# A change to a kernel

A Trainium2 kernel in Tile for eight cores. Each change is traced through the code before it is run; then its result is given, and at the end why.

## The inputs

From the reference program:

~~~python
D_MODEL = 1024
BATCH = 1
SEQ = 1024
DEPTH = 1
D_MIX = D_MODEL
N_HEADS_A = 8
HEAD_DIM_A = 64
DIL_CONFIGS = ((128, 1), (512, 4), (2048, 16))
Q_BLOCK = 128
N_HEADS_B = 8
QK_NOPE = 64
QK_ROPE = 32
V_DIM = 64
Q_LORA = 384
KV_LORA = 256
ROPE_BASE = 10000.0
D_FF = 2816
CONV_WIDTH = 3
EPS = 1e-6
NEG = -1e30
WIDTH_A = N_HEADS_A * HEAD_DIM_A
WIDTH_B = N_HEADS_B * V_DIM
IN_SIZES = (WIDTH_A, WIDTH_A, WIDTH_A, Q_LORA, KV_LORA, QK_ROPE)
D_IN = sum(IN_SIZES)
SPLIT_POINTS = tuple(int(v) for v in np.cumsum(IN_SIZES)[:-1])
kernel_name = "hybrid_dilated_swa_mla_convffn_sandwich"
_drawn_inputs = setup_float32
def setup_float32(seed: int = 0) -> dict:
    key = jax.random.key(0)
    ks = jax.random.split(key, 17)
    f32 = jnp.float32
    def gain(k, n):
        return 1.0 + 0.1 * jax.random.normal(k, (DEPTH, n), f32)
    def dense(k, fan_in, fan_out):
        return jax.random.normal(k, (DEPTH, fan_in, fan_out), f32) * fan_in ** -0.5
    return {
        "x": jax.random.normal(ks[0], (BATCH, SEQ, D_MODEL), f32),
        "norm_mix_pre": gain(ks[1], D_MODEL),
        "w_in": dense(ks[2], D_MODEL, D_IN),
        "q_lat_norm": gain(ks[3], Q_LORA),
        "w_uq": dense(ks[4], Q_LORA, N_HEADS_B * (QK_NOPE + QK_ROPE)),
        "kv_lat_norm": gain(ks[5], KV_LORA),
        "w_ukv": dense(ks[6], KV_LORA, N_HEADS_B * (QK_NOPE + V_DIM)),
        "out_norm_a": gain(ks[7], WIDTH_A),
        "out_norm_b": gain(ks[8], WIDTH_B),
        "w_o": dense(ks[9], D_MIX, D_MODEL),
        "norm_mix_post": gain(ks[10], D_MODEL),
        "norm_ffn_pre": gain(ks[11], D_MODEL),
        "w_up": dense(ks[12], D_MODEL, 2 * D_FF),
        "conv_w": jax.random.normal(ks[13], (DEPTH, CONV_WIDTH, 2 * D_FF), f32) * CONV_WIDTH ** -0.5,
        "conv_b": 0.02 * jax.random.normal(ks[14], (DEPTH, 2 * D_FF), f32),
        "w_down": dense(ks[15], D_FF, D_MODEL),
        "norm_ffn_post": gain(ks[16], D_MODEL),
    }
def setup_float32(seed=0):
    import zlib
    import numpy as np
    out = dict(_drawn_inputs(seed))
    spreads = {}
    factors = {'conv_b': 3.538}
    for name, (base, spread) in spreads.items():
        noise = np.random.default_rng([zlib.crc32(name.encode()), seed]).standard_normal(out[name].shape)
        drawn = base * np.exp(spread * noise) if base else spread * noise
        out[name] = __import__('jax').numpy.asarray(drawn.astype(out[name].dtype))
    for name, factor in factors.items():
        out[name] = (out[name] * factor).astype(out[name].dtype)
    return out
def setup_inputs():
    return {k: jnp.asarray(v).astype(jnp.bfloat16) for k, v in setup_float32(0).items()}
~~~

## The kernel

This version passes the check below. Lines that stand in the diff are not repeated here, as marked.

~~~python
import math
from contextlib import ExitStack
import ml_dtypes
import numpy as np
import concourse.bass as bass
from concourse import mybir
from concourse.libnrt import PhysicalAddress, get_dma_mask_from_physical, logical_to_physical_core_id
from concourse.kernels.custom_comms.operand import DstId, remote_transfer
BF = mybir.dt.bfloat16
F32 = mybir.dt.float32
ACT = mybir.ActivationFunctionType
ALU = mybir.AluOpType
AX = mybir.AxisListType
GROUPS = [list(range(8))]
EPS = 1e-6
# ... lines 16 to 38 stand in the diff
    ang = pos[:, None] * inv[None, :]
    c, s = np.cos(ang), np.sin(ang)
    return np.concatenate([c, c, -s, s], axis=1).astype(np.float32)
def _routes(arm):
    me = arm.logical % 8
    base = arm.logical - me
    legal = {}
    for r in range(8):
        ph = logical_to_physical_core_id(base + r, arm.node_id_4, trn_type="TRN2")
        legal[r] = (PhysicalAddress.from_phys(ph), get_dma_mask_from_physical(arm.pa.phys, ph))
    taken = 0
    plan = {}
    for r in sorted(range(8), key=lambda r: (bin(legal[r][1]).count("1"), (r - me) % 8)):
        free = legal[r][1] & ~taken
        e = [i for i in range(16) if free >> i & 1][:2]
        assert len(e) == 2
        m = (1 << e[0]) | (1 << e[1])
        taken |= m
        plan[r] = (legal[r][0], m)
    return me, plan, legal
def bc(ap, dim, n):
    a = ap.unsqueeze(dim)
    shape = list(a.shape)
    shape[dim] = n
    return a.broadcast_to(shape)
def kernel(tc, ins, outs):
    nc = tc.nc
# ... lines 66 to 74 stand in the diff
        mk[0, :, 0] = 0.0
# ... lines 76 to 96 stand in the diff
        for nm, n in (("norm_mix_pre", 8), ("q_lat_norm", 3), ("kv_lat_norm", 2), ("out_norm_a", 4), ("out_norm_b", 4), ("norm_mix_post", 8), ("norm_ffn_pre", 8)):
            G.dma_start(out=vrow[r0 : r0 + n], in_=ins[nm][0].rearrange("(t p) -> t p", p=128))
# ... lines 99 to 120 stand in the diff
        SY.dma_start(out=xh[1:2], in_=x8[bass.ds((pid + 1) % 8, 1), 0])
        hmask = main.tile([128, 2], F32, name="hmask")
        SY.dma_start(out=hmask[:], in_=t_mk[bass.ds(pid, 1)][0])
        crow = main.tile([88, 2, 128], BF, name="crow")
        cw = ins["conv_w"][0]
        for j in range(2):
            SY.dma_start(out=crow[44 * j : 44 * j + 44, 0], in_=cw[j].rearrange("(t p) -> t p", p=128))
        SY.dma_start(out=crow[0:44, 1], in_=cw[2].rearrange("(t p) -> t p", p=128))
# ... lines 129 to 189 stand in the diff
        cn = early.tile([128, 640], BF, name="cn")
        V.tensor_scalar(cn[:, 0:384], pcq[:, 0:384], st[:, 4:5], None, ALU.mult)
        A.mul(cn[:, 384:640], pckv[:, 0:256], st[:, 5:6])
        cos2, sin2 = rope[:, 0:32], rope[:, 32:64]
        kr = early.tile([128, 2, 32], F32, name="kr")
# ... lines 195 to 205 stand in the diff
                T.matmul(pq[:, b, 0:384], lhsT=cT[:, k], rhs=wuq[:, k, 384 * b : 384 * b + 384], start=k == 0, stop=k == 2)
        pkv = ps.tile([128, 2, 512], F32, name="pkv", tag="big")
        for b in range(2):
            for k in range(2):
                T.matmul(pkv[:, b], lhsT=cT[:, 3 + k], rhs=wukv[:, k, 512 * b : 512 * b + 512], start=k == 0, stop=k == 1)
        qf = early.tile([128, 8, 96], BF, name="qf")
        kf = early.tile([128, 8, 96], BF, name="kf")
        vs = early.tile([128, 8, 64], BF, name="vs")
        q4 = qf[:].rearrange("p (b h) c -> p b h c", b=2)
        k4 = kf[:].rearrange("p (b h) c -> p b h c", b=2)
        pq4 = pq[:, :, 0:384].rearrange("p b (h c) -> p b h c", c=96)
        pkv4 = pkv[:].rearrange("p b (h c) -> p b h c", c=128)
        A.mul(q4[:, :, :, 0:64], pq4[:, :, :, 0:64], SB)
        t1 = early.tile([128, 2, 2, 4, 32], F32, name="t1")
        b32 = lambda ap: bc(bc(ap, 1, 4), 1, 2)
        V.tensor_tensor(t1[:, 0], pq4[:, :, :, 64:96], b32(cos2), ALU.mult)
        V.tensor_tensor(t1[:, 1, :, :, 0:16], pq4[:, :, :, 80:96], b32(sin2[:, 0:16]), ALU.mult)
        V.tensor_tensor(t1[:, 1, :, :, 16:32], pq4[:, :, :, 64:80], b32(sin2[:, 16:32]), ALU.mult)
        V.tensor_tensor(t1[:, 0], t1[:, 0], t1[:, 1], ALU.add)
        V.tensor_scalar(q4[:, :, :, 64:96], t1[:, 0], SB, None, ALU.mult)
# ... lines 226 to 443 stand in the diff
~~~

## The check

Each version is built for the chip and then run in the instruction-level simulator with its race detector on. The run must end, and the outputs must be finite and agree with the reference within bounds. A version can fail by a data race, a semaphore race, a deadlock, NaN or inf, wrong values, a read of memory that it has not written, or a refusal by the build. The simulator fills memory that was never written with NaN and refuses most reads of bytes that still belong to an earlier tile. Tile gives a tile its slot at its first write; tiles of one tag take their slots in the order in which the code first writes them, while other ready work may be reordered; a deadlock over slots is found when the kernel is built.

## Change 1, to the kernel above

~~~diff
--- before.py
+++ after.py
@@ -16,23 +16,19 @@
 S, D = 1024, 1024
 FF = 2816
 NF = FF // 128
+NF1 = 8
 SB = 96 ** -0.5
 def input_shard_spec():
     return {}
-def _bias_tables():
+def _bias_table():
     x = np.arange(1920)[None, :]
     p = np.arange(128)[:, None]
     d = np.abs(x - 896 - p)
     mult = (d <= 64).astype(np.int64) + ((d % 4 == 0) & (d <= 256)) + (d % 16 == 0)
-    hi = np.zeros((8, 128, 1920), ml_dtypes.bfloat16)
-    lo = np.zeros((8, 128, 1920), ml_dtypes.bfloat16)
+    w = np.zeros((8, 128, 1920), np.float32)
     for h in range(8):
-        f = -(2.0 ** -(h + 1)) * d + np.log(np.maximum(mult, 1))
-        fh = f.astype(ml_dtypes.bfloat16)
-        fl = (f - fh.astype(np.float64)).astype(ml_dtypes.bfloat16)
-        hi[h] = np.where(mult > 0, fh.astype(np.float32), -1e30).astype(ml_dtypes.bfloat16)
-        lo[h] = np.where(mult > 0, fl.astype(np.float32), 0.0).astype(ml_dtypes.bfloat16)
-    return hi, lo
+        w[h] = np.where(mult > 0, -(2.0 ** -(h + 1)) * d + np.log(np.maximum(mult, 1)), -1e30)
+    return w
 def _rope_table():
     pos = np.arange(S, dtype=np.float32)
     inv = np.exp(-math.log(10000.0) * np.arange(0, 32, 2, dtype=np.float32) / 32).astype(np.float32)
@@ -66,9 +62,7 @@
     V, A, G, T, SY = nc.vector, nc.scalar, nc.gpsimd, nc.tensor, nc.sync
     es = ExitStack()
     with es:
-        hi_np, lo_np = _bias_tables()
-        t_hi = nc.inline_tensor(hi_np, name="bias_hi")
-        t_lo = nc.inline_tensor(lo_np, name="bias_lo")
+        t_w = nc.inline_tensor(_bias_table(), name="bias_tab")
         t_rope = nc.inline_tensor(_rope_table(), name="rope_tab")
         t_id = nc.inline_tensor(np.eye(128, dtype=ml_dtypes.bfloat16), name="ident_tab")
         mk = np.ones((8, 128, 2), np.float32)
@@ -76,21 +70,32 @@
         mk[7, :, 1] = 0.0
         t_mk = nc.inline_tensor(mk, name="halo_mask")
         pid = nc.sync.partition_id()
-        main = es.enter_context(tc.sbuf_pool(name="main", bufs=1))
-        work = es.enter_context(tc.sbuf_pool(name="work", bufs=2))
-        early_cm = ExitStack()
-        cc_cm = ExitStack()
-        early = early_cm.enter_context(tc.sbuf_pool(name="early", bufs=1))
+        main = es.enter_context(tc.sbuf_pool(name="main", bufs=1, side="left"))
+        attn_cm, early_cm, cc_cm, ps_cm = ExitStack(), ExitStack(), ExitStack(), ExitStack()
+        attn = attn_cm.enter_context(tc.sbuf_pool(name="attn", bufs=1, side="left"))
+        attw = attn_cm.enter_context(tc.sbuf_pool(name="attw", bufs=2, side="left"))
+        early = early_cm.enter_context(tc.sbuf_pool(name="early", bufs=1, side="right"))
+        ps = ps_cm.enter_context(tc.psum_pool(name="ps", bufs=2))
         x2 = ins["x"][0]
-        x_all = early.tile([128, 8, 1024], BF, name="x_all")
-        w_in, w_uq, w_ukv = ins["w_in"][0], ins["w_uq"][0], ins["w_ukv"][0]
-        ident = main.tile([128, 128], BF, name="ident")
-        SY.dma_start(out=ident[:], in_=t_id[:, :])
+        w_uq, w_ukv = ins["w_uq"][0], ins["w_ukv"][0]
+        win_k = ins["w_in"][0].rearrange("(k p) c -> p k c", p=128)
         x_own = main.tile([128, 1024], BF, name="x_own")
         SY.dma_start(out=x_own[:], in_=x2[bass.ds(pid * 128, 128), :])
-        w_lat = early.tile([128, 8, 672], BF, name="w_lat")
+        ident = main.tile([128, 128], BF, name="ident")
+        A.dma_start(out=ident[:], in_=t_id[:, :])
+        w_in = early.tile([128, 8, 2208], BF, name="w_in")
         for k in range(2):
-            SY.dma_start(out=w_lat[:, 4 * k : 4 * k + 4], in_=w_in.rearrange("(k p) c -> p k c", p=128)[:, 4 * k : 4 * k + 4, 1536:2208])
+            A.dma_start(out=w_in[:, 4 * k : 4 * k + 4, 1536:2208], in_=win_k[:, 4 * k : 4 * k + 4, 1536:2208])
+        for k in range(4):
+            SY.dma_start(out=w_in[:, 2 * k : 2 * k + 2, 0:1024], in_=win_k[:, 2 * k : 2 * k + 2, 0:1024])
+        wuq = early.tile([128, 3, 768], BF, name="wuq")
+        SY.dma_start(out=wuq[:], in_=w_uq.rearrange("(k p) c -> p k c", p=128))
+        wukv = early.tile([128, 2, 1024], BF, name="wukv")
+        SY.dma_start(out=wukv[:], in_=w_ukv.rearrange("(k p) c -> p k c", p=128))
+        rope = main.tile([128, 64], F32, name="rope")
+        SY.dma_start(out=rope[:], in_=t_rope[bass.ds(pid * 128, 128), :])
+        for k in range(2):
+            SY.dma_start(out=w_in[:, 4 * k : 4 * k + 4, 1024:1536], in_=win_k[:, 4 * k : 4 * k + 4, 1024:1536])
         vrow = main.tile([40, 128], BF, name="vrow")
         r0 = 0
         vecs = {}
@@ -99,22 +104,9 @@
             vecs[nm] = r0
             r0 += n
         NV = r0
-        for t in range(4):
-            A.dma_start(out=x_all[:, 2 * t : 2 * t + 2], in_=x2.rearrange("(t p) d -> p t d", p=128)[:, 2 * t : 2 * t + 2])
-        w_qkv = early.tile([128, 8, 192], BF, name="w_qkv")
-        wv_in = w_in.rearrange("(k p) c -> p k c", p=128)
-        for j in range(3):
-            SY.dma_start(out=w_qkv[:, :, 64 * j : 64 * j + 64], in_=wv_in[:, :, bass.ds(pid * 64 + 512 * j, 64)])
-        wuq = early.tile([128, 3, 768], BF, name="wuq")
-        SY.dma_start(out=wuq[:], in_=w_uq.rearrange("(k p) c -> p k c", p=128))
-        wukv = early.tile([128, 2, 1024], BF, name="wukv")
-        SY.dma_start(out=wukv[:], in_=w_ukv.rearrange("(k p) c -> p k c", p=128))
-        rope = main.tile([128, 64], F32, name="rope")
-        SY.dma_start(out=rope[:], in_=t_rope[bass.ds(pid * 128, 128), :])
-        whi = early.tile([128, 1920], BF, name="whi")
-        wlo = early.tile([128, 640], BF, name="wlo")
-        SY.dma_start(out=whi[:], in_=t_hi[bass.ds(pid, 1)][0])
-        SY.dma_start(out=wlo[:], in_=t_lo[bass.ds(pid, 1)][0][:, 640:1280])
+        W = attn.tile([128, 1920], F32, name="W")
+        for j in range(2):
+            SY.dma_start(out=W[64 * j : 64 * j + 64], in_=t_w[bass.ds(pid, 1)][0][64 * j : 64 * j + 64])
         xh = main.tile([2, 1024], BF, name="xh")
         x8 = x2.rearrange("(t p) d -> t p d", p=128)
         SY.dma_start(out=xh[0:1], in_=x8[bass.ds((pid + 7) % 8, 1), 127])
@@ -129,61 +121,62 @@
         SY.dma_start(out=crow[44:88, 1], in_=ins["conv_b"][0].rearrange("(t p) -> t p", p=128))
         gpost = main.tile([128, 1024], BF, name="gpost")
         SY.dma_start(out=gpost[:], in_=ins["norm_ffn_post"][0].partition_broadcast(128))
-        w_up = main.tile([128, 8, 2 * FF], BF, name="w_up")
-        wup_in = ins["w_up"][0].rearrange("(k p) c -> p k c", p=128)
-        for c0 in range(0, NF, 2):
-            for off in (0, FF):
-                a = off + c0 * 128
-                SY.dma_start(out=w_up[:, :, a : a + 256], in_=wup_in[:, :, a : a + 256])
         epst = main.tile([128, 1], F32, name="epst")
         V.memset(epst[:], EPS)
         ones = main.tile([128, 128], BF, name="ones")
         V.memset(ones[:], 1.0)
-        recv_qk = early.tile([128, 8, 2, 128], BF, name="recv_qk")
-        recv_v = early.tile([128, 8, 128], BF, name="recv_v")
+        recv_a = attn.tile([128, 8, 2, 128], BF, name="recv_a")
+        recv_va = attn.tile([128, 8, 128], BF, name="recv_va")
+        recv_b = attn.tile([128, 8, 2, 128], BF, name="recv_b")
+        recv_vb = attn.tile([128, 8, 128], BF, name="recv_vb")
         yr = main.tile([128, 8, 130], BF, name="yr")
-        G.memset(recv_v[:, :, 64:128], 1.0)
-        V.memset(recv_qk[96:97], 1.0)
+        yA = attn.tile([64, 1026], BF, name="yA")
+        yB = attn.tile([64, 1026], BF, name="yB")
+        for y in (yA, yB):
+            V.memset(y[:, 0:1], 0.0)
+            V.memset(y[:, 1025:1026], 0.0)
+        V.memset(recv_va[:, :, 64:128], 1.0)
+        V.memset(recv_vb[:, :, 64:128], 1.0)
+        V.memset(recv_b[96:97], 1.0)
         A.preload_act_table_set("natural_log_exp_and_others")
-        ps_cm = ExitStack()
-        ps = ps_cm.enter_context(tc.psum_pool(name="ps", bufs=2))
+        cc = cc_cm.enter_context(tc.collective(replica_groups=GROUPS, shared_outs=[recv_a[0:64], recv_va[:, :, 0:64], recv_b[0:96], recv_vb[:, :, 0:64], yr[:]], sems=4))
+        def exchange(parts, sem):
+            for arm in tc.SwitchCoreId([mybir.EngineType.Pool], n=256):
+                me, plan, _ = _routes(arm)
+                for srcf, dstf in parts:
+                    cc.remote_dma_fused([
+                        remote_transfer(dst_ids=[DstId(rid=pa.rid, pnc=pa.pnc)], dma_engine_mask=m, remote_sem=cc.sems[sem].sem, src=srcf(r), dst=dstf(me))
+                        for r, (pa, m) in plan.items()
+                    ])
+        def rstd(out, ss, scale):
+            A.activation(out, ss, ACT.Ln, bias=epst[: ss.shape[0]], scale=scale)
+            A.activation(out, out, ACT.Exp, scale=-0.5)
         pv = ps.tile([128, 40], BF, name="pv", tag="s")
         T.transpose(pv[:, 0:NV], vrow[0:NV], ident[0:NV, 0:NV])
         gv = main.tile([128, 40], F32, name="gv")
         V.tensor_copy(gv[:, 0:NV], pv[:, 0:NV])
         def gcol(nm, k):
             return gv[:, vecs[nm] + k : vecs[nm] + k + 1]
-        pc = ps.tile([128, 2, 128], BF, name="pc", tag="s")
-        for j in range(2):
-            T.transpose(pc[:, j, 0:88], crow[:, j], ident[0:88, 0:88])
-        cv = main.tile([128, 4, 44], F32, name="cv")
-        V.tensor_copy(cv[:].rearrange("p (a b) c -> p a b c", a=2), pc[:, :, 0:88].rearrange("p a (b c) -> p a b c", b=2))
-        for k in range(3):
-            G.tensor_scalar(wuq[:, k], wuq[:, k], gcol("q_lat_norm", k), None, ALU.mult)
-        for k in range(2):
-            G.tensor_scalar(wukv[:, k], wukv[:, k], gcol("kv_lat_norm", k), None, ALU.mult)
-        for k in range(8):
-            G.tensor_scalar(w_qkv[:, k], w_qkv[:, k], gcol("norm_mix_pre", k), None, ALU.mult)
-        def rstd(out, ss, scale):
-            A.activation(out, ss, ACT.Ln, bias=epst[: ss.shape[0]], scale=scale)
-            A.activation(out, out, ACT.Exp, scale=-0.5)
-        junk = work.tile([128, 1024], BF, name="junk", tag="w2k")
+        def gb(nm, a, b, n):
+            return bc(gv[:, vecs[nm] + a : vecs[nm] + b], 2, n)
+        junk = early.tile([128, 1024], BF, name="junk")
         st = main.tile([128, 16], F32, name="st")
         A.activation(junk[:], x_own[:], ACT.Square, accum_out=st[:, 0:1])
         rstd(st[:, 1:2], st[:, 0:1], 1.0 / D)
-        dg = work.tile([128, 128], BF, name="dg")
+        dg = early.tile([128, 128], BF, name="dg")
         V.tensor_scalar(dg[:], ident[:], st[:, 1:2], None, ALU.mult)
         pho = ps.tile([128, 8, 128], F32, name="pho", tag="big")
         for k in range(8):
             T.matmul(pho[:, k], lhsT=x_own[:, 128 * k : 128 * k + 128], rhs=dg[:], start=True, stop=True)
         hTo = early.tile([128, 8, 128], BF, name="hTo")
-        V.tensor_tensor(hTo[:], pho[:], bc(gv[:, 0:8], 2, 128), ALU.mult)
+        for j in range(2):
+            V.tensor_tensor(hTo[:, 4 * j : 4 * j + 4], pho[:, 4 * j : 4 * j + 4], gb("norm_mix_pre", 4 * j, 4 * j + 4, 128), ALU.mult)
         pcq = ps.tile([128, 512], F32, name="pcq", tag="s")
         pckv = ps.tile([128, 512], F32, name="pckv", tag="s")
         for k in range(8):
-            T.matmul(pcq[:, 0:384], lhsT=hTo[:, k], rhs=w_lat[:, k, 0:384], start=k == 0, stop=k == 7)
-        for k in range(8):
-            T.matmul(pckv[:, 0:288], lhsT=hTo[:, k], rhs=w_lat[:, k, 384:672], start=k == 0, stop=k == 7)
+            T.matmul(pcq[:, 0:384], lhsT=hTo[:, k], rhs=w_in[:, k, 1536:1920], start=k == 0, stop=k == 7)
+        for k in range(8):
+            T.matmul(pckv[:, 0:288], lhsT=hTo[:, k], rhs=w_in[:, k, 1920:2208], start=k == 0, stop=k == 7)
         A.activation(junk[:, 0:384], pcq[:, 0:384], ACT.Square, scale=384 ** -0.5, accum_out=st[:, 2:3])
         A.activation(junk[:, 384:640], pckv[:, 0:256], ACT.Square, scale=1.0 / 16, accum_out=st[:, 3:4])
         rstd(st[:, 4:6], st[:, 2:4], 1.0)
@@ -195,11 +188,25 @@
         V.tensor_tensor(kr[:, 0], pckv[:, 256:288], cos2, ALU.mult)
         V.tensor_tensor(kr[:, 1, 0:16], pckv[:, 272:288], sin2[:, 0:16], ALU.mult)
         V.tensor_tensor(kr[:, 1, 16:32], pckv[:, 256:272], sin2[:, 16:32], ALU.mult)
+        pqa = ps.tile([128, 8, 128], F32, name="pqa", tag="big")
+        for m in range(8):
+            for k in range(8):
+                T.matmul(pqa[:, m], lhsT=w_in[:, k, 128 * m : 128 * m + 128], rhs=hTo[:, k], start=k == 0, stop=k == 7)
+        qka = early.tile([128, 4, 2, 128], BF, name="qka")
+        A.mul(qka[:, :, 0], pqa[:, 0:4], 0.125)
+        V.tensor_copy(qka[:, :, 1], pqa[:, 4:8])
+        pva = ps.tile([128, 512], F32, name="pva", tag="o")
+        for k in range(8):
+            T.matmul(pva[:], lhsT=hTo[:, k], rhs=w_in[:, k, 1024:1536], start=k == 0, stop=k == 7)
+        va = early.tile([128, 8, 64], BF, name="va")
+        A.copy(va[:].rearrange("p h c -> p (h c)"), pva[:])
+        exchange([(lambda r: qka[64 * (r % 2) : 64 * (r % 2) + 64, r // 2], lambda me: recv_a[0:64, me]), (lambda r: va[:, r], lambda me: recv_va[:, me, 0:64])], 0)
+        cc.wait_inc(cc.sems[0], 32, acquire=[recv_a[0:64], recv_va[:, :, 0:64]])
         pct = ps.tile([128, 5, 128], BF, name="pct", tag="s")
         for k in range(5):
             T.transpose(pct[:, k], cn[:, 128 * k : 128 * k + 128], ident[:])
         cT = early.tile([128, 5, 128], BF, name="cT")
-        V.tensor_copy(cT[:], pct[:])
+        V.tensor_tensor(cT[:], pct[:], gb("q_lat_norm", 0, 5, 128), ALU.mult)
         pq = ps.tile([128, 2, 512], F32, name="pq", tag="big")
         for b in range(2):
             for k in range(3):
@@ -226,218 +233,257 @@
         A.copy(k4[:, :, :, 0:64], pkv4[:, :, :, 0:64])
         V.tensor_tensor(kf[:, :, 64:96], bc(kr[:, 0], 1, 8), bc(kr[:, 1], 1, 8), ALU.add)
         V.tensor_copy(vs[:].rearrange("p (b h) c -> p b h c", b=2), pkv4[:, :, :, 64:128])
-        pqk = ps.tile([128, 8, 2, 128], BF, name="pqk", tag="big")
-        for h in range(8):
-            T.transpose(pqk[0:96, h, 0], qf[:, h], ident[:])
-            T.transpose(pqk[0:96, h, 1], kf[:, h], ident[:])
         qks = early.tile([128, 8, 2, 128], BF, name="qks")
-        A.copy(qks[0:96, 0:4], pqk[0:96, 0:4])
-        V.tensor_copy(qks[0:96, 4:8], pqk[0:96, 4:8])
-        cc = cc_cm.enter_context(tc.collective(replica_groups=GROUPS, shared_outs=[recv_qk[0:96], recv_v[:, :, 0:64], yr[:]], sems=3))
-        def exchange(parts, sem):
-            for arm in tc.SwitchCoreId([mybir.EngineType.Pool], n=256):
-                me, plan, _ = _routes(arm)
-                for srcf, dstf in parts:
-                    cc.remote_dma_fused([
-                        remote_transfer(dst_ids=[DstId(rid=pa.rid, pnc=pa.pnc)], dma_engine_mask=m, remote_sem=cc.sems[sem].sem, src=srcf(r), dst=dstf(me))
-                        for r, (pa, m) in plan.items()
-                    ])
-        exchange([(lambda r: qks[0:96, r], lambda me: recv_qk[0:96, me]), (lambda r: vs[:, r], lambda me: recv_v[:, me, 0:64])], 0)
-        cc.wait_inc(cc.sems[0], 32, acquire=[recv_qk[0:96], recv_v[:, :, 0:64]])
+        for w, f in enumerate((qf, kf)):
+            pqk = ps.tile([128, 8, 128], BF, name="pqk", tag="s")
+            for h in range(8):
+                T.transpose(pqk[0:96, h], f[:, h], ident[:])
+            if w:
+                V.tensor_copy(qks[0:96, :, w], pqk[0:96])
+            else:
+                A.copy(qks[0:96, :, w], pqk[0:96])
+        exchange([(lambda r: qks[0:96, r], lambda me: recv_b[0:96, me]), (lambda r: vs[:, r], lambda me: recv_vb[:, me, 0:64])], 1)
+        cc.wait_inc(cc.sems[1], 32, acquire=[recv_b[0:96], recv_vb[:, :, 0:64]])
+        pc = ps.tile([128, 2, 128], BF, name="pc", tag="s")
+        for j in range(2):
+            T.transpose(pc[:, j, 0:88], crow[:, j], ident[0:88, 0:88])
+        cv = main.tile([128, 4, 44], F32, name="cv")
+        V.tensor_copy(cv[:].rearrange("p (a b) c -> p a b c", a=2), pc[:, :, 0:88].rearrange("p a (b c) -> p a b c", b=2))
         xT = main.tile([128, 8, 130], BF, name="xT")
         px = ps.tile([128, 8, 128], BF, name="px", tag="s")
         for k in range(8):
             T.transpose(px[:, k], x_own[:, 128 * k : 128 * k + 128], ident[:])
-        V.tensor_copy(xT[:, :, 1:129], px[:])
+        A.copy(xT[:, :, 1:129], px[:])
         px2 = ps.tile([128, 8, 2], BF, name="px2", tag="s")
         for k in range(8):
             T.transpose(px2[:, k], xh[:, 128 * k : 128 * k + 128], ident[0:2, 0:2])
         V.tensor_copy(xT[:, :, 0:1], px2[:, :, 0:1])
         V.tensor_copy(xT[:, :, 129:130], px2[:, :, 1:2])
-        hT = early.tile([128, 8, 1024], BF, name="hT")
-        sa = main.tile([128, 16], F32, name="sa")
-        for t in range(8):
-            A.activation(junk[:], x_all[:, t], ACT.Square, accum_out=sa[:, t : t + 1])
-            rstd(sa[:, 8 + t : 9 + t], sa[:, t : t + 1], 1.0 / D)
-            dgt = work.tile([128, 128], BF, name="dgt")
-            V.tensor_scalar(dgt[:], ident[:], sa[:, 8 + t : 9 + t], None, ALU.mult)
-            ph = ps.tile([128, 8, 128], F32, name="ph", tag="big")
-            for k in range(8):
-                T.matmul(ph[:, k], lhsT=x_all[:, t, 128 * k : 128 * k + 128], rhs=dgt[:], start=True, stop=True)
-            V.tensor_copy(hT[:, :, 128 * t : 128 * t + 128], ph[:])
-        qT = early.tile([128, 1024], BF, name="qT")
-        kT = early.tile([128, 1024], BF, name="kT")
-        vA = early.tile([128, 8, 128], BF, name="vA")
-        G.memset(vA[:, :, 64:128], 1.0)
-        G.memset(kT[64:65], 1.0)
-        for hf in range(2):
-            c = slice(512 * hf, 512 * hf + 512)
-            pqkA = ps.tile([128, 512], F32, name="pqkA", tag="o")
-            for k in range(8):
-                T.matmul(pqkA[:], lhsT=w_qkv[:, k, 0:128], rhs=hT[:, k, c], start=k == 0, stop=k == 7)
-            A.mul(qT[0:64, c], pqkA[0:64], 0.125)
-            V.tensor_copy(kT[0:64, c], pqkA[64:128])
-        pvA = ps.tile([128, 8, 64], F32, name="pvA", tag="o")
-        for t in range(8):
-            for k in range(8):
-                T.matmul(pvA[:, t], lhsT=hT[:, k, 128 * t : 128 * t + 128], rhs=w_qkv[:, k, 128:192], start=k == 0, stop=k == 7)
-        V.tensor_copy(vA[:, :, 0:64], pvA[:])
-        def attention(name, K, qf_, kf_, qaug, vt, bias, ybuf):
-            mneg = main.tile([128, 8], F32, name=f"mx_{name}")
-            mnb = main.tile([128, 8], BF, name=f"mnb_{name}")
-            for t in range(8):
-                pm = ps.tile([128, 1024], F32, name="pm", tag="big")
-                for j in range(2):
-                    T.matmul(pm[:, 512 * j : 512 * j + 512], lhsT=qf_(128 * t, 128, K), rhs=kf_(512 * j, 512, K), start=True, stop=True)
-                if bias:
-                    x0 = 896 - 128 * t
-                    jk = work.tile([128, 1024], BF, name="jk", tag="w2k")
-                    V.tensor_tensor_reduce(jk[:], pm[:], whi[:, x0 : x0 + 1024], 1.0, -3e38, ALU.add, ALU.max, mneg[:, t : t + 1])
-                else:
-                    V.tensor_reduce(mneg[:, t : t + 1], pm[:], AX.X, ALU.max)
-            for hf in range(2):
-                V.tensor_scalar(mnb[:, 4 * hf : 4 * hf + 4], mneg[:, 4 * hf : 4 * hf + 4], -1.0, None, ALU.mult)
-                pr = ps.tile([1, 512], F32, name="pr", tag="s")
-                for t in range(4):
-                    T.matmul(pr[:, 128 * t : 128 * t + 128], lhsT=mnb[:, 4 * hf + t : 4 * hf + t + 1], rhs=ident[:], start=True, stop=True)
-                A.copy(qaug(hf), pr[:])
-            for hf in range(2):
-                po = ps.tile([128, 512], F32, name="po", tag="o")
-                for j in range(8):
-                    pS = ps.tile([128, 512], F32, name="pS", tag="s")
-                    T.matmul(pS[:], lhsT=kf_(128 * j, 128, K + 1), rhs=qf_(512 * hf, 512, K + 1), start=True, stop=not bias)
-                    if bias:
-                        x0 = 512 * hf - 128 * j + 896
-                        near = [i for i in range(4) if abs(4 * hf + i - j) <= 2]
-                        T.matmul(pS[:], lhsT=ident[:], rhs=whi[:, x0 : x0 + 512], start=False, stop=not near)
-                        if near:
-                            a, b = 128 * near[0], 128 * near[-1] + 128
-                            T.matmul(pS[:, a:b], lhsT=ident[:], rhs=wlo[:, x0 + a - 640 : x0 + b - 640], start=False, stop=True)
-                    pt = work.tile([128, 512], BF, name="pt")
-                    A.activation(pt[:], pS[:], ACT.Exp)
-                    T.matmul(po[:], lhsT=vt[:, j], rhs=pt[:], start=j == 0, stop=j == 7)
-                rc = work.tile([64, 512], F32, name="rc", tag="w2k")
-                V.reciprocal(rc[:], po[64:128])
-                V.tensor_tensor(ybuf[0:64, 1 + 512 * hf : 513 + 512 * hf], po[0:64], rc[:], ALU.mult)
-        yA = early.tile([64, 1026], BF, name="yA")
-        yB = early.tile([64, 1026], BF, name="yB")
-        for y in (yA, yB):
-            V.memset(y[:, 0:1], 0.0)
-            V.memset(y[:, 1025:1026], 0.0)
-        attention("a", 64, lambda o, n, k: qT[0:k, o : o + n], lambda o, n, k: kT[0:k, o : o + n], lambda hf: qT[64:65, 512 * hf : 512 * hf + 512], vA, True, yA)
-        exchange([(lambda r: yA[0:64, 128 * r : 128 * r + 130], lambda me: yr[64 * (me % 2) : 64 * (me % 2) + 64, me // 2])], 1)
-        cc.wait_inc(cc.sems[1], 16, acquire=[yr[:, 0:4]])
-        def bq(w):
-            def f(o, n, k):
-                if n == 128:
-                    return recv_qk[0:k, o // 128, w]
-                return recv_qk[0:k, o // 128 : (o + n) // 128, w]
-            return f
-        attention("b", 96, bq(0), bq(1), lambda hf: recv_qk[96:97, 4 * hf : 4 * hf + 4, 0], recv_v, False, yB)
-        exchange([(lambda r: yB[0:64, 128 * r : 128 * r + 130], lambda me: yr[64 * (me % 2) : 64 * (me % 2) + 64, 4 + me // 2])], 2)
-        cc.wait_inc(cc.sems[2], 16, acquire=[yr[:, 4:8]])
+        early_cm.close()
+        late = es.enter_context(tc.sbuf_pool(name="late", bufs=1, side="right", reuse_waits="tile"))
+        w_o = late.tile([128, 8, 1024], BF, name="w_o")
+        w_up = late.tile([128, 8, 2 * FF], BF, name="w_up")
+        w_dn1 = late.tile([128, NF1, 1024], BF, name="w_dn1")
+        wup_in = ins["w_up"][0].rearrange("(k p) c -> p k c", p=128)
+        wdn_in = ins["w_down"][0].rearrange("(k p) c -> p k c", p=128)
+        wo_in = ins["w_o"][0].rearrange("(k p) c -> p k c", p=128)
+        bulk = []
+        def load(dst, src):
+            i = SY.dma_start(out=dst, in_=src)
+            if len(bulk) >= 5:
+                tc.add_manual_dep(i.ins, bulk[-5].ins.name, mybir.DependencyInfo(mybir.DependencyClass.Sync, mybir.DependencyReason.DATA), reason="bounded backlog")
+            bulk.append(i)
+        for k in range(8):
+            load(w_o[:, k], wo_in[:, k])
+        for c0 in range(0, NF, 2):
+            for off in (0, FF):
+                a = off + c0 * 128
+                for k in range(2):
+                    load(w_up[:, 4 * k : 4 * k + 4, a : a + 256], wup_in[:, 4 * k : 4 * k + 4, a : a + 256])
+        for f in range(NF1):
+            load(w_dn1[:, f], wdn_in[:, f])
+        PT = attn.tile([128, 8, 1024], BF, name="PT")
+        mxa = attn.tile([128, 16], F32, name="mxa")
+        mxb = attn.tile([128, 8], F32, name="mxb")
+        mnb = attn.tile([128, 8], BF, name="mnb")
+        Pt = {}
+        def a_front(t):
+            pm = ps.tile([128, 1024], F32, name="pm", tag="big")
+            for j in range(2):
+                T.matmul(pm[:, 512 * j : 512 * j + 512], lhsT=recv_a[0:64, t, 0], rhs=recv_a[0:64, 4 * j : 4 * j + 4, 1], start=True, stop=True)
+            sb = attw.tile([128, 1024], F32, name="sb")
+            x0 = 896 - 128 * t
+            V.tensor_tensor_reduce(sb[:], pm[:], W[:, x0 : x0 + 1024], 1.0, -3e38, ALU.add, ALU.max, mxa[:, t : t + 1])
+            V.tensor_scalar(mxa[:, 8 + t : 9 + t], mxa[:, t : t + 1], -1.0, None, ALU.mult)
+            P = attw.tile([128, 1024], BF, name="P")
+            A.activation(P[:], sb[:], ACT.Exp, bias=mxa[:, 8 + t : 9 + t])
+            Pt[t] = P
+        def a_back(t):
+            pT = ps.tile([128, 8, 128], BF, name="pT", tag="s")
+            for j in range(8):
+                T.transpose(pT[:, j], Pt[t][:, 128 * j : 128 * j + 128], ident[:])
+            if t % 2:
+                V.tensor_copy(PT[:, :, 128 * t : 128 * t + 128], pT[:])
+            else:
+                A.copy(PT[:, :, 128 * t : 128 * t + 128], pT[:])
+        def finish(po, ybuf, hf):
+            rc = attw.tile([64, 512], F32, name="rc")
+            V.reciprocal(rc[:], po[64:128])
+            V.tensor_tensor(ybuf[0:64, 1 + 512 * hf : 513 + 512 * hf], po[0:64], rc[:], ALU.mult)
+        def a_pv(hf):
+            po = ps.tile([128, 512], F32, name="po", tag="o")
+            for j in range(8):
+                T.matmul(po[:], lhsT=recv_va[:, j], rhs=PT[:, j, 512 * hf : 512 * hf + 512], start=j == 0, stop=j == 7)
+            finish(po, yA, hf)
+        def b_p1(t):
+            pm = ps.tile([128, 1024], F32, name="pm", tag="big")
+            for j in range(2):
+                T.matmul(pm[:, 512 * j : 512 * j + 512], lhsT=recv_b[0:96, t, 0], rhs=recv_b[0:96, 4 * j : 4 * j + 4, 1], start=True, stop=True)
+            V.tensor_reduce(mxb[:, t : t + 1], pm[:], AX.X, ALU.max)
+        def b_row(hf):
+            V.tensor_scalar(mnb[:, 4 * hf : 4 * hf + 4], mxb[:, 4 * hf : 4 * hf + 4], -1.0, None, ALU.mult)
+            pr = ps.tile([1, 512], F32, name="pr", tag="s")
+            for t in range(4):
+                T.matmul(pr[:, 128 * t : 128 * t + 128], lhsT=mnb[:, 4 * hf + t : 4 * hf + t + 1], rhs=ident[:], start=True, stop=True)
+            A.copy(recv_b[96:97, 4 * hf : 4 * hf + 4, 0], pr[:].rearrange("p (a b) -> p a b", a=4))
+        pob = {}
+        def b_p2(hf, j):
+            if j == 0:
+                pob[hf] = ps.tile([128, 512], F32, name="pob", tag="o")
+            po = pob[hf]
+            pS = ps.tile([128, 512], F32, name="pS", tag="s")
+            T.matmul(pS[:], lhsT=recv_b[0:97, j, 1], rhs=recv_b[0:97, 4 * hf : 4 * hf + 4, 0], start=True, stop=True)
+            pt = attw.tile([128, 512], BF, name="pt")
+            A.activation(pt[:], pS[:], ACT.Exp)
+            T.matmul(po[:], lhsT=recv_vb[:, j], rhs=pt[:], start=j == 0, stop=j == 7)
+            if j == 7:
+                finish(po, yB, hf)
+        a_front(0)
+        a_front(1)
+        a_back(0)
+        a_front(2)
+        a_back(1)
+        a_front(3)
+        a_back(2)
+        b_p1(0)
+        a_back(3)
+        for t in range(1, 4):
+            b_p1(t)
+        b_row(0)
+        a_pv(0)
+        for i in range(4):
+            a_front(4 + i)
+            b_p2(0, 2 * i)
+            b_p2(0, 2 * i + 1)
+            if i:
+                a_back(3 + i)
+        b_p1(4)
+        a_back(7)
+        b_p1(5)
+        a_pv(1)
+        exchange([(lambda r: yA[0:64, 128 * r : 128 * r + 130], lambda me: yr[64 * (me % 2) : 64 * (me % 2) + 64, me // 2])], 2)
+        b_p1(6)
+        b_p1(7)
+        b_row(1)
+        for j in range(8):
+            b_p2(1, j)
+        cc.wait_inc(cc.sems[2], 16, acquire=[yr[:, 0:4]])
+        exchange([(lambda r: yB[0:64, 128 * r : 128 * r + 130], lambda me: yr[64 * (me % 2) : 64 * (me % 2) + 64, 4 + me // 2])], 3)
+        cc.wait_inc(cc.sems[3], 16, acquire=[yr[:, 4:8]])
         cc_cm.close()
-        early_cm.close()
-        late = es.enter_context(tc.sbuf_pool(name="late", bufs=1, reuse_waits="tile"))
-        w_o = late.tile([128, 8, 1024], BF, name="w_o")
-        for k in range(2):
-            SY.dma_start(out=w_o[:, 4 * k : 4 * k + 4], in_=ins["w_o"][0].rearrange("(k p) c -> p k c", p=128)[:, 4 * k : 4 * k + 4])
-        for k in range(8):
-            nm = "out_norm_a" if k < 4 else "out_norm_b"
-            G.tensor_scalar(w_o[:, k], w_o[:, k], gcol(nm, k % 4), None, ALU.mult)
-        w_dn = late.tile([128, NF, 1024], BF, name="w_dn")
-        wdn_in = ins["w_down"][0].rearrange("(k p) c -> p k c", p=128)
-        for c0 in range(0, NF, 2):
-            SY.dma_start(out=w_dn[:, c0 : c0 + 2], in_=wdn_in[:, c0 : c0 + 2])
-        sq = late.tile([128, 8, 130], BF, name="sq")
-        yn = late.tile([128, 8, 130], BF, name="yn")
-        rr = late.tile([128, 4, 130], F32, name="rr")
+        attn_cm.close()
+        lw = es.enter_context(tc.sbuf_pool(name="lw", bufs=2, side="left", reuse_waits="tile"))
+        late2 = es.enter_context(tc.sbuf_pool(name="late2", bufs=1, side="left", reuse_waits="tile"))
+        sq = late2.tile([128, 8, 130], BF, name="sq")
+        yg = late2.tile([128, 8, 130], BF, name="yg")
+        yn = late2.tile([128, 8, 130], BF, name="yn")
+        rr = late2.tile([128, 4, 130], F32, name="rr")
+        x1 = late2.tile([128, 8, 130], F32, name="x1")
+        h2 = late2.tile([128, 8, 130], BF, name="h2")
+        zg = late2.tile([128, 8, 130], F32, name="zg")
+        aT = late2.tile([128, NF, 128], BF, name="aT")
+        w_dn2 = late2.tile([128, NF - NF1, 1024], BF, name="w_dn2")
+        for f in range(NF1, NF):
+            load(w_dn2[:, f - NF1], wdn_in[:, f])
+        pz = [ps.tile([128, 4, 256], F32, name=f"pz{i}", tag="big") for i in range(2)]
         for g in range(2):
             a = slice(4 * g, 4 * g + 4)
             V.tensor_tensor(sq[:, a], yr[:, a], yr[:, a], ALU.mult)
+            V.tensor_tensor(yg[:, a], yr[:, a], gb(("out_norm_a", "out_norm_b")[g], 0, 4, 130), ALU.mult)
             p1 = ps.tile([128, 130], F32, name="p1", tag="s")
             for k in range(4):
                 T.matmul(p1[:], lhsT=ones[:], rhs=sq[:, 4 * g + k], start=k == 0, stop=k == 3)
             rstd(rr[:, g], p1[:], 1.0 / 512)
-            V.tensor_tensor(yn[:, a], yr[:, a], bc(rr[:, g], 1, 4), ALU.mult)
-        pz = [ps.tile([128, 4, 256], F32, name=f"pz{i}", tag="big") for i in range(2)]
-        for m in range(8):
-            for k in range(8):
-                T.matmul(pz[m // 4][:, m % 4, 0:130], lhsT=w_o[:, k, 128 * m : 128 * m + 128], rhs=yn[:, k], start=k == 0, stop=k == 7)
+            V.tensor_tensor(yn[:, a], yg[:, a], bc(rr[:, g], 1, 4), ALU.mult)
+            with tc.manual_schedule(engines={mybir.EngineType.PE}):
+                for m in range(8):
+                    for k in range(4 * g, 4 * g + 4):
+                        T.matmul(pz[m // 4][:, m % 4, 0:130], lhsT=w_o[:, k, 128 * m : 128 * m + 128], rhs=yn[:, k], start=k == 0 and m % 2 == 0, stop=k == 7)
         recv_o = w_o
-        cc = es.enter_context(tc.collective(replica_groups=GROUPS, shared_outs=[recv_o[:]], sems=1))
+        cc = es.enter_context(tc.collective(replica_groups=GROUPS, shared_outs=[recv_o[:]], sems=2))
+        p2 = ps.tile([128, 130], F32, name="p2", tag="s")
         for i in range(2):
             A.activation(sq[:, 4 * i : 4 * i + 4], pz[i][:, :, 0:130], ACT.Square)
-        p2 = ps.tile([128, 130], F32, name="p2", tag="s")
-        for k in range(8):
-            T.matmul(p2[:], lhsT=ones[:], rhs=sq[:, k], start=k == 0, stop=k == 7)
+            V.tensor_tensor(zg[:, 4 * i : 4 * i + 4], pz[i][:, :, 0:130], gb("norm_mix_post", 4 * i, 4 * i + 4, 130), ALU.mult)
+            for k in range(4 * i, 4 * i + 4):
+                T.matmul(p2[:], lhsT=ones[:], rhs=sq[:, k], start=k == 0, stop=k == 7)
         rstd(rr[:, 2], p2[:], 1.0 / D)
-        x1 = late.tile([128, 8, 130], F32, name="x1")
-        for k in range(8):
-            zt = work.tile([128, 130], F32, name="zt")
-            V.scalar_tensor_tensor(zt[:], pz[k // 4][:, k % 4, 0:130], gcol("norm_mix_post", k), rr[:, 2], ALU.mult, ALU.mult)
-            V.tensor_tensor(x1[:, k], zt[:], xT[:, k], ALU.add)
-            A.activation(sq[:, k], x1[:, k], ACT.Square)
         p3 = ps.tile([128, 130], F32, name="p3", tag="s")
-        for k in range(8):
-            T.matmul(p3[:], lhsT=ones[:], rhs=sq[:, k], start=k == 0, stop=k == 7)
+        for i in range(2):
+            a = slice(4 * i, 4 * i + 4)
+            V.tensor_tensor(zg[:, a], zg[:, a], bc(rr[:, 2], 1, 4), ALU.mult)
+            V.tensor_tensor(x1[:, a], zg[:, a], xT[:, a], ALU.add)
+            A.activation(sq[:, a], x1[:, a], ACT.Square)
+            for k in range(4 * i, 4 * i + 4):
+                T.matmul(p3[:], lhsT=ones[:], rhs=sq[:, k], start=k == 0, stop=k == 7)
+        for i in range(2):
+            a = slice(4 * i, 4 * i + 4)
+            V.tensor_tensor(zg[:, a], x1[:, a], gb("norm_ffn_pre", 4 * i, 4 * i + 4, 130), ALU.mult)
         rstd(rr[:, 3], p3[:], 1.0 / D)
         V.tensor_tensor(rr[:, 3, 0:1], rr[:, 3, 0:1], hmask[:, 0:1], ALU.mult)
         V.tensor_tensor(rr[:, 3, 129:130], rr[:, 3, 129:130], hmask[:, 1:2], ALU.mult)
-        h2 = late.tile([128, 8, 130], BF, name="h2")
-        for k in range(8):
-            V.scalar_tensor_tensor(h2[:, k], x1[:, k], gcol("norm_ffn_pre", k), rr[:, 3], ALU.mult, ALU.mult)
-        x1b = late.tile([128, 8, 128], BF, name="x1b")
+        for i in range(2):
+            a = slice(4 * i, 4 * i + 4)
+            V.tensor_tensor(h2[:, a], zg[:, a], bc(rr[:, 3], 1, 4), ALU.mult)
+        x1b = late2.tile([128, 8, 128], BF, name="x1b")
         G.tensor_copy(x1b[:], x1[:, :, 1:129])
         px1 = ps.tile([128, 8, 128], BF, name="px1", tag="s")
         for k in range(8):
             T.transpose(px1[:, k], x1b[:, k], ident[:])
-        x1r = late.tile([128, 1024], BF, name="x1r")
+        x1r = late2.tile([128, 1024], BF, name="x1r")
         A.copy(x1r[:], px1[:].rearrange("p k c -> p (k c)"))
         ps_cm.close()
         pu_pool = es.enter_context(tc.psum_pool(name="pu", bufs=4, reuse_waits="tile"))
         pd_pool = es.enter_context(tc.psum_pool(name="pd", bufs=1, reuse_waits="tile"))
         pd = [pd_pool.tile([128, 512], F32, name=f"pd{i}") for i in range(2)]
-        aT = late.tile([128, NF, 128], BF, name="aT")
-        def down(f):
-            for i in range(2):
-                T.matmul(pd[i][:], lhsT=aT[:, f], rhs=w_dn[:, f, 512 * i : 512 * i + 512], start=f == 0, stop=f == NF - 1)
+        def down(f, i):
+            w = w_dn1[:, f] if f < NF1 else w_dn2[:, f - NF1]
+            T.matmul(pd[i][:], lhsT=aT[:, f], rhs=w[:, 512 * i : 512 * i + 512], start=f == 0, stop=f == NF - 1)
         for f in range(NF):
             pu = pu_pool.tile([128, 2, 256], F32, name="pu")
             for s in range(2):
                 c0 = s * FF + f * 128
                 for k in range(8):
                     T.matmul(pu[:, s, 0:130], lhsT=w_up[:, k, c0 : c0 + 128], rhs=h2[:, k], start=k == 0, stop=k == 7)
-            ct = work.tile([128, 2, 128], F32, name="ct")
+            ct = lw.tile([128, 2, 128], F32, name="ct")
             for s in range(2):
                 i = s * NF + f
                 A.activation(ct[:, s], pu[:, s, 1:129], ACT.Identity, bias=cv[:, 3, i : i + 1], scale=cv[:, 1, i : i + 1])
                 V.scalar_tensor_tensor(ct[:, s], pu[:, s, 0:128], cv[:, 0, i : i + 1], ct[:, s], ALU.mult, ALU.add)
                 V.scalar_tensor_tensor(ct[:, s], pu[:, s, 2:130], cv[:, 2, i : i + 1], ct[:, s], ALU.mult, ALU.add)
-            gl = work.tile([128, 128], F32, name="gl")
+            gl = lw.tile([128, 128], F32, name="gl")
             A.activation(gl[:], ct[:, 0], ACT.Gelu_apprx_tanh)
             V.tensor_tensor(aT[:, f], gl[:], ct[:, 1], ALU.mult)
-            if f >= 2:
-                down(f - 2)
-        down(NF - 2)
-        down(NF - 1)
-        sf = late.tile([128, 4], F32, name="sf")
-        for i in range(2):
-            A.activation(junk[:, 512 * i : 512 * i + 512], pd[i][:], ACT.Square, scale=1.0 / 32, accum_out=sf[:, i : i + 1])
-        V.tensor_tensor(sf[:, 2:3], sf[:, 0:1], sf[:, 1:2], ALU.add)
-        rstd(sf[:, 3:4], sf[:, 2:3], 1.0)
-        og = late.tile([128, 1024], BF, name="og")
+            if f >= 3:
+                down(f - 3, 0)
+                down(f - 3, 1)
+        for i in range(2):
+            for f in range(NF - 3, NF):
+                down(f, i)
+        sf = late2.tile([128, 4], F32, name="sf")
+        jn = late2.tile([128, 2, 512], BF, name="jn")
+        A.activation(jn[:, 0], pd[0][:], ACT.Square, accum_out=sf[:, 0:1])
+        A.activation(jn[:, 1], pd[1][:], ACT.Square, accum_out=sf[:, 1:2])
+        G.tensor_tensor(sf[:, 2:3], sf[:, 0:1], sf[:, 1:2], ALU.add)
+        G.tensor_scalar(sf[:, 2:3], sf[:, 2:3], 1.0 / D, EPS, ALU.mult, ALU.add)
+        G.tensor_scalar(sf[:, 3:4], sf[:, 2:3], -0.5, None, ALU.pow)
+        og = late2.tile([128, 1024], BF, name="og")
+        of = late2.tile([128, 1024], BF, name="of")
+        out_v = outs[0][0].rearrange("(t p) d -> p t d", p=128)
         for i in range(2):
             c = slice(512 * i, 512 * i + 512)
-            of = work.tile([128, 512], F32, name="of", tag="w2k")
-            V.scalar_tensor_tensor(of[:], pd[i][:], sf[:, 3:4], gpost[:, c], ALU.mult, ALU.mult)
-            V.tensor_tensor(og[:, c], of[:], x1r[:, c], ALU.add)
-        for arm in tc.SwitchCoreId([mybir.EngineType.Pool], n=256):
-            me, plan, legal = _routes(arm)
-            pa, m = legal[0]
-            e = [i for i in range(16) if m >> i & 1][:8]
-            m = sum(1 << i for i in e)
-            cc.remote_dma_fused([remote_transfer(dst_ids=[DstId(rid=pa.rid, pnc=pa.pnc)], dma_engine_mask=m, remote_sem=cc.sems[0].sem, src=og[:], dst=recv_o[:, me])])
-            if me == 0:
-                cc.wait_inc(cc.sems[0], 8 * len(e), acquire=[recv_o[:]])
-        SY.dma_start(out=outs[0][0].rearrange("(t p) d -> p t d", p=128), in_=recv_o[:])
+            if i == 0:
+                V.scalar_tensor_tensor(of[:, c], pd[i][:], sf[:, 3:4], gpost[:, c], ALU.mult, ALU.mult)
+            else:
+                A.mul(jn[:, i], pd[i][:], sf[:, 3:4])
+                V.tensor_tensor(of[:, c], jn[:, i], gpost[:, c], ALU.mult)
+            V.tensor_tensor(og[:, c], of[:, c], x1r[:, c], ALU.add)
+            for arm in tc.SwitchCoreId([mybir.EngineType.Pool], n=256):
+                me, plan, legal = _routes(arm)
+                pa, m = legal[0]
+                e = [j for j in range(16) if m >> j & 1][:8]
+                m = sum(1 << j for j in e)
+                cc.remote_dma_fused([remote_transfer(dst_ids=[DstId(rid=pa.rid, pnc=pa.pnc)], dma_engine_mask=m, remote_sem=cc.sems[i].sem, src=og[:, c], dst=recv_o[:, me, c])])
+                if me == 0:
+                    cc.wait_inc(cc.sems[i], 8 * len(e), acquire=[recv_o[:, :, c]])
+            SY.dma_start(out=out_v[:, :, c], in_=recv_o[:, :, c])
~~~

### Trace

1. Hunks in order.
- Constants: `NF1 = 8`; one float32 table `w` replaces `hi`/`lo`.
- Pools: `main`, `attn`, `attw` on the left; `early` on the right; `ps` opened sooner; `work` removed.
- Loads: `w_in` whole, `W` in float32; `x_all`, `w_qkv`, `whi`, `wlo` removed.
- Receive tiles `recv_a`, `recv_va`, `recv_b`, `recv_vb`; collective opened sooner with `sems=4`.
- Part A is projected for own tokens and exchanged.
- Latent gains move to `cT`; `pqk` becomes two "s" tiles.
- `early_cm.close()` moves ahead of attention; `late` opens on the right; `load` carries manual dependencies.
- Attention is split into `a_front`, `a_back`, `a_pv`, `b_p1`, `b_row`, `b_p2`.
- `attn_cm.close()`, then `lw` and `late2`; `pz` in two halves; tail in two column halves with `sems=2`.

2. SBUF space. `main` is about 12.8 KB per partition. `attn` is W 7680 + receives 12288 + yA/yB about 4160 + PT 16384 + small ones, about 40.6 KB. `attw` is 2 × (4096+2048+2048+1024) = 18432. `late` is 16384 + 90112 + 16384 = 122880. The sum is about 194.8 KB. Afterwards `lw` 3072 and `late2` about 63.3 KB replace `attn`/`attw`: about 202.1 KB. The Trainium skill's SBUF page leaves about 208 KiB, 212992 bytes; both fit by more than 10 KB.

3. PSUM space. "big" is two slots of two banks, "s" two of one, "o" two of one: eight banks. A bf16 `[128,8,128]` tile is 2048 bytes, one bank. `pu` four plus `pd` two afterwards. All fit.

4. Does every head get its own data in exchange 0? `pqa[:, m]` uses columns 128m: m = 0..3 are Q head pairs, 4..7 are K. For r=0, `qka[0:64, 0]`; for r=5, `qka[64:128, 2]`; for r=7, `qka[64:128, 3]`. Each is [64,2,128], as is `recv_a[0:64, me]`. `va[:, r]` is [128,64], as is `recv_va[:, me, 0:64]`. `hTo` already carries `norm_mix_pre`, so raw `w_in` is right. Only partitions 0..63 of `recv_a` are read; columns 64:128 of both V tiles come from `V.memset`.

5. Semaphore counts. Each core sends two parts on two engines to each of eight cores: 8 × 2 × 2 = 32 arrivals on sems 0 and 1; one part gives 16 on sems 2 and 3. Each exchange has its own semaphore, so no increment of one meets another's wait. Every send precedes its own wait, so no ring of waits forms among cores.

6. Gains. `vecs` gives norm_mix_pre 0, q_lat_norm 8, kv_lat_norm 11. `gb("q_lat_norm", 0, 5, 128)` reads columns 8..12, three Q and two KV, matching `cT`'s five blocks. `cn` carries no gain. Likewise `yg` takes four columns per group and `yr` is laid out as 64·(head%2), head//2, so `w_o` needs no scaling.

7. Part A attention. With t=0, x0=896 and d=|key−p|; t=7 gives x0=0, d=|key−896−p|, and x0+1024 reaches 1024; t=0 reaches 1920, the edge. `mxa` holds maxima and negatives in 16 columns. `P` has queries on partitions; the transposes make `PT[:, j, 128t..]` keys by queries. `recv_va[:, j]` as stationary gives 64 values and 64 copies of the denominator. The diagonal is always unmasked, so no row sums to zero.

8. Slots in the interleave. `P` has two slots: front(2) reuses t=0 after back(0); front(4) reuses t=2 after back(2); i=1 front(5) reuses t=3 after back(3); i=2 front(6) follows back(4); i=3 front(7) follows back(5). Is any "o" tile stuck? First writes run po(0), pob[0], po(1), pob[1]; po(1) takes the slot that `finish(po, yA, 0)` frees, and pob[1] the slot freed at `j == 7` of hf=0, both earlier in the code. `pT`, `pr`, `pS` are each consumed before two more "s" tiles. No cycle.

9. Part B. `b_row(0)` needs mxb 0..3, filled by b_p1(0..3); `b_row(1)` needs 4..7, filled before it. Row 96 is set to 1.0 by `V.memset(recv_b[96:97], 1.0)`, then the Q half is replaced. K=97 operands are fully written: 0..95 acquired, 96 local.

10. Accumulation bits in `pz`. A bank holds m even at columns 0..129 and m odd at 256..385. `start=k == 0 and m % 2 == 0` clears the bank once; m odd, k=0 finds clear bits and overwrites; g=1, k=4..7 adds. The PSUM page allows this idiom on disjoint columns, provided the even group is issued first, and `tc.manual_schedule(engines={mybir.EngineType.PE})` fixes that.

11. In `pqa` four groups per bank use their own start. Could m=1 start inside m=0's group, since `w_in` lands in k pairs? That would lose a partial sum. The text keeps k innermost, and PE starts matmuls in issue order. The printed lines neither fence nor interleave it. Unproved.

12. Does early reuse race with remote reads? `qks` and `vs` are sources of exchange 1, and `early_cm.close()` now precedes `cc_cm.close()`. `wait_inc` on sems[1] proves arrivals only, not own sends. The tiles of `late` land on the same right-hand bytes. Release of a tile depends on all its accessors, the remote DMAs among them, and `reuse_waits="tile"` makes the new tiles wait on those releases. Whether completion of the local read is tracked stands in no printed line.

13. Backlog dependencies: from the sixth load on, `bulk[-5]` names the load five earlier, which is already issued on the same queue. Read as "new waits on old", no cycle. SY holds nothing that attention needs behind these loads.

14. The `w_dn2` loads wait for `attn` releases, after the exchanges close; `w_dn2[:, f - NF1]` covers 0..13 and `down` selects the same index. f runs 3 behind; the tail adds 19, 20, 21 for each i, with stop at 21.

15. Tail. The sum of squares is scaled by 1/D and EPS added, then power −0.5 on GpSimd, operands all in SBUF. Correct against the earlier Ln/Exp form. `A.mul(jn[:, 1]...)` overwrites after its Square; tracked. Halves go to disjoint columns of `recv_o` on separate semaphores, and core 0 waits for each half before its store.

16. Weighing: no certain fault emerges. The riskiest new access is the load into freed `early` bytes while sends may read them, closed by accessor-based release under `reuse_waits="tile"`; the `pqa` grouping comes second. The forecast is a pass, with a data race as the likeliest alternative.

Verdict before the run: it passes the check (chance of passing: 75 in 100).

### Result

The version was refused by the build.

~~~text
AssertionError: tensor_scalar on nc.gpsimd: op0=pow and op1=bypass must each be one of bypass, add, subtract, mult, max, min, is_equal, is_gt, is_ge, is_le, is_lt, the Pool engine's TENSOR_SCALAR op set (neuron-cc: NCC_IXCG966 "Instruction engine check failed (Pool)"; a bit-vector op pair is a Vector-engine-only form there, NCC_IBIR766). not_equal and the bit-vector ops run on nc.vector.tensor_scalar; divide, pow, mod and abs_max on neither engine's tensor_scalar
~~~

## Trying a fix

The message refuses a tensor_scalar on nc.gpsimd with op0=pow and op1=bypass. One printed line has that form: `G.tensor_scalar(sf[:, 3:4], sf[:, 2:3], -0.5, None, ALU.pow)`, which change 1 put in place of `rstd(sf[:, 3:4], sf[:, 2:3], 1.0)`. The message also denies pow on the Vector engine, so a move to `V` cannot help. The line before it uses mult and add, which are both allowed. A repair must supply (sum/D + EPS)^-0.5 from the unscaled sum of squares. `rstd` computes Ln(scale * in + EPS) and then Exp at scale -0.5, so `1.0 / D` as its scale does this and takes over the mult and add line as well. Keeping that line would add EPS twice. No other printed line uses pow.

~~~diff
--- before.py
+++ after.py
@@ -466,6 +466,5 @@
         A.activation(jn[:, 1], pd[1][:], ACT.Square, accum_out=sf[:, 1:2])
         G.tensor_tensor(sf[:, 2:3], sf[:, 0:1], sf[:, 1:2], ALU.add)
-        G.tensor_scalar(sf[:, 2:3], sf[:, 2:3], 1.0 / D, EPS, ALU.mult, ALU.add)
-        G.tensor_scalar(sf[:, 3:4], sf[:, 2:3], -0.5, None, ALU.pow)
+        rstd(sf[:, 3:4], sf[:, 2:3], 1.0 / D)
         og = late2.tile([128, 1024], BF, name="og")
         of = late2.tile([128, 1024], BF, name="of")
~~~

No pow remains, and `rstd` is already used at three places of the tail. The two Squares carry no scale, so `1.0 / D` gives the mean of 1024 squares and `epst` adds EPS once; `epst` lies in `main` and is still live. No tile or semaphore count changes. The refusal came while the code was being traced, so a slot deadlock, a race on freed `early` bytes or a fault in the `pz` accumulation could still show. A pass is the likelier result. Chance of passing: 76 in 100.

The patched version stopped with an error in the simulator.

~~~text
concourse.bass_interp.WorkerFailure: Worker process crashed during simulation: 1 (exit code 1), 2 (exit code 1), 3 (exit code 1), 4 (exit code 1), 5 (exit code 1), 6 (exit code 1), 7 (exit code 1), 8 (exit code 1)
Worker 1 raised RuntimeError: I-2398: start=False matmul into pz0_2335 outside an open accumulation group in that PSUM bank (none started, already stopped, or the data belongs to another group): missing start=True?
(The other workers' errors are in this exception's `raised`, and on stderr.)
~~~

### A second try, on top of the first

The run shows the first fault gone: the version builds, and a fault it hid now shows. Worker 1 refuses I-2398, a start=False matmul into `pz0_2335` outside an open accumulation group of its bank. Each `pz` bank holds an even m and the odd m after it, and only even m has a start. So m=1 never opens a group. Its k=0 comes while m=0's group is open, and its k=4 comes after m=0 has stopped at k=7 in g=1. The message names neither m nor k. Spanning both g leaves two sums open per bank, and a start for each would clear the other's bits. A repair must close one sum before the next opens, so each g gets its own complete group, and the halves are added in float32 `zg`. This keeps g=0 early.

~~~diff
--- before.py
+++ after.py
@@ -399,11 +399,17 @@
                 for m in range(8):
                     for k in range(4 * g, 4 * g + 4):
-                        T.matmul(pz[m // 4][:, m % 4, 0:130], lhsT=w_o[:, k, 128 * m : 128 * m + 128], rhs=yn[:, k], start=k == 0 and m % 2 == 0, stop=k == 7)
+                        T.matmul(pz[m // 4][:, m % 4, 0:130], lhsT=w_o[:, k, 128 * m : 128 * m + 128], rhs=yn[:, k], start=k == 4 * g, stop=k == 4 * g + 3)
+            for i in range(2):
+                b = slice(4 * i, 4 * i + 4)
+                if g == 0:
+                    V.tensor_copy(zg[:, b], pz[i][:, :, 0:130])
+                else:
+                    V.tensor_tensor(zg[:, b], pz[i][:, :, 0:130], zg[:, b], ALU.add)
         recv_o = w_o
         cc = es.enter_context(tc.collective(replica_groups=GROUPS, shared_outs=[recv_o[:]], sems=2))
         p2 = ps.tile([128, 130], F32, name="p2", tag="s")
         for i in range(2):
-            A.activation(sq[:, 4 * i : 4 * i + 4], pz[i][:, :, 0:130], ACT.Square)
-            V.tensor_tensor(zg[:, 4 * i : 4 * i + 4], pz[i][:, :, 0:130], gb("norm_mix_post", 4 * i, 4 * i + 4, 130), ALU.mult)
+            A.activation(sq[:, 4 * i : 4 * i + 4], zg[:, 4 * i : 4 * i + 4], ACT.Square)
+            V.tensor_tensor(zg[:, 4 * i : 4 * i + 4], zg[:, 4 * i : 4 * i + 4], gb("norm_mix_post", 4 * i, 4 * i + 4, 130), ALU.mult)
             for k in range(4 * i, 4 * i + 4):
                 T.matmul(p2[:], lhsT=ones[:], rhs=sq[:, k], start=k == 0, stop=k == 7)
~~~

Every sum in `pz` is now four matmuls with its own start and stop, in fixed PE order, so no group is open when a bank neighbour starts. The g=1 start clears bits only after `zg` has taken the g=0 data. `zg` already exists, so space is unchanged, and the Square reads it before the gain overwrites it, which Tile orders. Attention ran before this point, but the later exchange, the tail and the comparison of values are still unproved. A pass is likelier. Chance of passing: 82 in 100.

The patched version passed the check.

The run confirms that `rstd` in place of the `pow` line and one complete group per `g` pass together; the patched version was not run on a chip. The patch cures both faults for the check but orders more than needed: g=1 matmuls now wait for copies out of `pz`, and PSUM no longer adds the halves. For `pz` it answers only the simulator's group accounting, since the flags before it already gave the right sum by the skill's PSUM rules. "A repair must close one sum before the next opens" is too strong by those rules: one group per bank, stopped at its last matmul, gives the same sum.

## Why change 1 failed

The first rule comes from the message: the Pool engine's `tensor_scalar` has a fixed set of ops, and `pow` is outside it. Before change 1 the value came from `rstd`, a Ln and an Exp on the scalar engine, so no such op reached Pool.

The second fault lies in the start and stop flags of the `pz` loop. In this kernel the simulator refuses a matmul into `pz` without start once the bank's group has stopped. That the refused matmul is one after such a stop is inferred: the message lists other cases too, and the patch gave each sum its own start as well as its own stop. In g=1, m=0 stops at k=7, and m=1 then adds k=4 to the same bank without a start. The k=0 matmul of m=1 in g=0 comes while the group is open and finds clear bits. The Trainium skill's PSUM page, "PSUM — Partial Sum Buffer", allows that on disjoint columns and says that the last flag has no observable effect on hardware, so this objection is to the group's bookkeeping, not to the sum. Before the change each m ran all eight k in one group, so no stop fell between a start and its own later matmuls.

On a chip. The build refuses this version, so no program exists and nothing reaches a chip.

The trace in hindsight. Step 15 went wrong. It closed the `pow` line with "operands all in SBUF" and the algebra against the Ln/Exp form. Memory legality was checked; whether the Pool engine's `tensor_scalar` has `pow` was assumed. In the printed code the other `G.tensor_scalar` calls use only `ALU.mult` or `ALU.mult, ALU.add`, so `pow` was a new op there and needed its own check. No printed line states the Pool op set, so the rule had to be known.

Step 10 tested only the start flag of `pz`. Its account of the bits holds, but it did not follow `stop=k == 7` through g=1, where the even m stops before the odd m of the same bank has finished.

Step 16 ranked the reuse of `early` bytes and the grouping of `pqa` first. The patches touch neither, and the patched version passes with both, so neither fails the check.

To carry over. When a change moves a small computation onto the Pool engine, check the ALU op against the op set of that instruction form on that engine, apart from operand memory and arithmetic. When sums share a PSUM bank, follow the stop flag through the real issue order as well as the start flag: the start flag decides the sum on trn2, while the simulator's check also counts the stop.
